# A change to a kernel

A Trainium2 kernel in Tile. Each change is traced through the code before it is run; then its result is given, and at the end why.

## The inputs

From the reference program:

~~~python
D_MODEL = 1024
BATCH = 1
SEQ = 256
DEPTH = 2
PLE_DIM = 256
MIX_WIDTH = 256
N_BRANCH = 4
S5_WIDTH = MIX_WIDTH
S5_GROUP = 16
S5_GROUPS = S5_WIDTH // S5_GROUP
S5_STATE = 64
MLA_HEADS = 4
MLA_NOPE = 64
MLA_ROPE = 32
MLA_V = 64
MLA_Q_LORA = 192
MLA_KV_LORA = 128
Q_BLOCK = 128
HG_HEADS = 4
HG_K = 64
HG_V = 64
HG_CHUNK = 16
RET_HEADS = 4
RET_K = 64
RET_V = 64
RET_CHUNK = 64
D_FF = 3584
N_EXPERTS = 8
TOP_K = 2
D_FF_EXPERT = 3584
MOE_BLOCK = 128
N_DENSE = (DEPTH + 1) // 2
N_MOE = DEPTH // 2
ROPE_BASE = 10000.0
EPS = 1e-5
NEG_INF = -1e30
ALPHA = (2 * DEPTH) ** 0.25
BETA = (8 * DEPTH) ** -0.25
IN_SPLITS = (S5_WIDTH, MLA_Q_LORA, MLA_KV_LORA, MLA_ROPE,
             HG_HEADS * HG_K, HG_HEADS * HG_K, HG_HEADS * HG_V, HG_HEADS * HG_V,
             RET_HEADS * RET_K, RET_HEADS * RET_K, RET_HEADS * RET_V, RET_HEADS * RET_V,
             N_BRANCH * D_MODEL)
D_IN = sum(IN_SPLITS)
kernel_name = 'hybrid_gated_s5_mla_hgrn2_retnet_deepnorm'
~~~

The reference program's inputs, by name, type and shape:

~~~text
x: float32 [1, 256, 1024]
p: float32 [2, 1, 256, 256]
positions: int32 [1, 256]
w_in: float32 [2, 1024, 6752]
s5_a_re: float32 [2, 16, 64]
s5_a_im: float32 [2, 16, 64]
s5_log_dt: float32 [2, 16]
s5_b_re: float32 [2, 16, 64, 16]
s5_b_im: float32 [2, 16, 64, 16]
s5_c_re: float32 [2, 16, 16, 64]
s5_c_im: float32 [2, 16, 16, 64]
s5_d: float32 [2, 256]
s5_w_glu: float32 [2, 256, 256]
mla_q_norm: float32 [2, 192]
mla_kv_norm: float32 [2, 128]
mla_w_uq: float32 [2, 192, 384]
mla_w_ukv: float32 [2, 128, 512]
hg_lb_raw: float32 [2, 256]
hg_norm: float32 [2, 256]
ret_gn_g: float32 [2, 256]
ret_gn_b: float32 [2, 256]
w_branch: float32 [2, 4, 256, 1024]
w_o: float32 [2, 1024, 1024]
ln1_g: float32 [2, 1024]
ln1_b: float32 [2, 1024]
ff_w_gate: float32 [1, 1024, 3584]
ff_w_up: float32 [1, 1024, 3584]
ff_w_down: float32 [1, 3584, 1024]
moe_router: float32 [1, 1024, 8]
moe_w_gate: float32 [1, 8, 1024, 3584]
moe_w_up: float32 [1, 8, 1024, 3584]
moe_w_down: float32 [1, 8, 3584, 1024]
ple_w_gate: float32 [2, 1024, 1024]
ple_w_proj: float32 [2, 256, 1024]
ln2_g: float32 [2, 1024]
ln2_b: float32 [2, 1024]
~~~

## The kernel

This version passes the check below. Parts that the changes do not touch are left out, as marked.

~~~python
import math
from contextlib import ExitStack
import numpy as np
import concourse.bass as bass
import concourse.tile as tile
from concourse import mybir
from concourse._compat import with_exitstack
F32 = mybir.dt.float32
F32R = mybir.dt.float32r
I32 = mybir.dt.int32
U8 = mybir.dt.uint8
U32 = mybir.dt.uint32
AF = mybir.ActivationFunctionType
OP = mybir.AluOpType
PSUM = bass.MemoryType.PSUM
AX = mybir.AxisListType
P = 128
T = 256
NT = 2
D = 1024
KD = D // P
DEPTH = 2
DIN = 6752
FF = 3584
NE = 8
# ... lines 26 to 28 left out
C_E = 0
# ... lines 30 to 70 left out
def split_const(x, bits, n):
    out = []
    for _ in range(n - 1):
# ... lines 74 to 76 left out
        out.append(v)
# ... lines 78 to 81 left out
def tile_trunk(ctx, tc, x, p, positions, w_in, s5_a_re, s5_a_im, s5_log_dt, s5_b_re, s5_b_im, s5_c_re, s5_c_im,
               s5_d, s5_w_glu, mla_q_norm, mla_kv_norm, mla_w_uq, mla_w_ukv, hg_lb_raw, hg_norm,
               ret_gn_g, ret_gn_b, w_branch, w_o, ln1_g, ln1_b, ff_w_gate, ff_w_up, ff_w_down,
               moe_router, moe_w_gate, moe_w_up, moe_w_down, ple_w_gate, ple_w_proj, ln2_g, ln2_b,
               cst_d, msk_d, out, dbg=None, stop=None):
    nc = tc.nc
    V, G_, S, PE = nc.vector, nc.gpsimd, nc.scalar, nc.tensor
    def dr(t, off, ap):
        return bass.AP(tensor=t.tensor, offset=t.offset + off, ap=ap)
# ... lines 91 to 93 left out
    sm = ctx.enter_context(tc.tile_pool(name="sm", bufs=4))
    drp = ctx.enter_context(tc.tile_pool(name="drp", bufs=1, space=bass.MemoryType.DRAM))
    ph = {}
# ... lines 97 to 100 left out
    def mm_bank(name):
        return ps.tile([P, 512], F32, tag="mm", bufs=4, name=name)
    def ax_bank(name):
        return ps.tile([P, 512], F32, tag="ax", bufs=4, name=name)
    def tmp(name, shape=None):
        return ph["tmp"].tile(shape or [P, 512], F32, tag="t2", bufs=ph["t2"], name=name)
    class Stream:
        def __init__(self):
            self.blocks, self.loaded, self.raws = [], 0, {}
            self.pieces, self.split, self.used, self.parts = [], 0, 0, {}
            self.free = [(wp, "raw", RAW_BUFS)] * RAW_BUFS
            self.pair = [((wp, "pair", HL_BUFS), None)] * HL_BUFS
            self.eng = V
        def add(self, key, src, cuts):
            b = len(self.blocks)
            self.blocks.append(src)
            for n, c in enumerate(cuts):
                self.pieces.append((key + (n,), b, c, n == len(cuts) - 1))
# ... lines 119 to 129 left out
        def start(self, n=None, cuts=1):
            for _ in range(len(self.free) if n is None else n):
                self.load(cuts)
        def grow(self, slots):
            self.free += slots
            self.start()
# ... lines 136 to 142 stand in the diff
                src = self.raws[b][0][:, r, c]
                slot = self.pair.pop(0)
                self.pair.append(slot)
                shape = [P, src.shape[1], src.shape[2]]
                n = shape[1] * shape[2]
                if n <= 1024:
                    both = slot[0][0].tile([P, 2] + shape[1:], F32R, tag=slot[0][1], bufs=slot[0][2], name="wparts")
                    hi, lo = both[:, 0], both[:, 1]
                else:
                    hi, lo = (q[0].tile(shape, F32R, tag=q[1], bufs=q[2], name="w" + t) for q, t in zip(slot, ("hi", "lo")))
                S.activation(hi, src, AF.Copy)
                eng = self.eng
                eng.tensor_tensor(lo, src, hi.bitcast(F32), op=OP.subtract)
                self.parts[self.split] = (hi, lo)
                self.split += 1
                if last:
                    self.free.append(self.raws.pop(b)[1])
                    self.load()
        def take(self, *key, further=True):
            assert self.pieces[self.used][0][:-1] == key, (self.pieces[self.used], key)
            self.ahead(self.used + (len(self.pair) if further else 1))
            r = self.parts.pop(self.used)
            self.used += 1
            return r
        def next(self):
            self.ahead(self.used + len(self.pair))
    RAW_BUFS, HL_BUFS, MORE_BUFS = 3, 3, 11
    T2, Y_BUFS = 12, 2
    ws = Stream()
    ALL = slice(None)
    def halves(n, per):
        return [(slice(r, r + per), ALL) for r in range(0, n, per)]
    side = []
    def start_side(gen):
        side.append([gen, 0])
        return side[-1]
# ... lines 179 to 195 left out
    def mm3(o, ah, al, bh, bl, start, stop):
        PE.matmul(o, ah, bh, start=start, stop=False)
        PE.matmul(o, ah, bl, start=False, stop=False)
        PE.matmul(o, al, bh, start=False, stop=stop)
    def rows(t, r0, k, c0, n, ld):
        return dr(t, r0 * ld + c0, [[ld, P], [ld * P, k], [1, n]])
    x_mid = drp.tile([T, D], F32, name="x_mid")
    x_rows = drp.tile([T, D], F32, name="x_rows")
    y_rows = drp.tile([(NE - 1) * P + 1, D], F32, name="y_rows")
    NONE = (NE - 1) * P
    def load_x(i):
        t = act.tile([P, NT, D], F32, tag="x", bufs=1, name="xt")
        for tt in range(NT):
# ... lines 209 to 217 left out
    ident = cst[:, C_E:C_E + P]
# ... lines 219 to 266 left out
    def setup(ready, pad):
# ... lines 268 to 285 left out
        for tt in range(NT):
# ... lines 287 to 305 left out
        S.activation(rcos, angr, AF.Sin, scale=0.5)
        S.activation(stab, thr, AF.Sin)
        S.activation(hh, thr, AF.Sin, scale=0.5)
# ... lines 309 to 322 left out
        V.tensor_scalar(ctab, hh, 1.0, None, op0=OP.add)
# ... lines 324 to 334 left out
        V.tensor_tensor(near, zc, z, op=OP.is_equal)
        V.copy_predicated(em, near, ser)
        yield 1
        nre, nim, den, t1, t2 = (small(n) for n in ("nre", "nim", "den", "t1", "t2"))
        V.tensor_scalar(mag, em, 1.0, None, op0=OP.add)
# ... lines 340 to 388 left out
    def s5_setup(i, s5, pad, bank, turn):
# ... lines 390 to 416 left out
        s5v = [ph["tmp"].tile([P, 8, 4, 32], F32, tag="t4", bufs=ph["t4"], name=n) for n in ("s5vr", "s5vi")]
        w = ph["tmp"].tile([P, 8, 4, 32], F32, tag="t4", bufs=ph["t4"], name="s5w")
# ... lines 419 to 446 left out
        for r in range(2):
            yield from turn()
            for h in range(2):
                tp = bank("vtp")
# ... lines 451 to 482 left out
        s5.update(q=s5q, vt=vt, toep=toep, dec=dec, c=rtc[:, gs, :], s=rts[:, gs, :], d=d_col(i))
    def split_out(hi, lo, src, scale=None):
        if scale is None:
            S.activation(hi, src, AF.Copy)
            V.tensor_sub(lo, src, hi.bitcast(F32))
        else:
            S.activation(hi, src, AF.Copy, scale=scale)
            V.scalar_tensor_tensor(lo, src, scale, hi.bitcast(F32), op0=OP.mult, op1=OP.subtract)
    def new_parts():
        return [act.tile([P, KD, T], F32R, tag=t, bufs=1, name=t) for t in ("xh", "xl")]
    def channel_parts(src, tt, hi, lo):
        tsl = slice(tt * P, tt * P + P)
        for h in range(2):
            tp = ax_bank("xtp")
# ... lines 497 to 500 left out
        G_.tensor_scalar(ap, ap, scale, EPS, op0=OP.mult, op1=OP.add)
        G_.tensor_tensor(ap, ap, mhalf[:, 0:n], op=OP.pow)
    def row_stats(src, tt):
        st = sm.tile([P, 2, 6], F32, tag="st", name="st")
# ... lines 505 to 510 left out
    def normalize(src, tt, mv, gb, dst=None, halves=(0, 1)):
# ... lines 512 to 521 left out
            t = [ph["more"][0].tile([P, 2, 512], F32, tag="ye", bufs=2, name="gb") for _ in range(2)]
# ... lines 523 to 527 left out
    def proj_tok(hi, lo, key, n, name, pieces=4, by_tile=False):
        banks = [mm_bank(name) for _ in range(NT)]
        def products(q, tt, w):
            tsl = slice(tt * P, tt * P + P)
            for r in range(2):
                kk = 2 * q + r
# ... lines 534 to 549 left out
    def proj_feat(hi, lo, key, nf, name):
        banks = [mm_bank(name) for _ in range(nf // 2)]
        per = 8 // nf
        for q in range(KD // per):
            wh, wl = ws.take(*key, q // 2)
            for r in range(per):
                kk = per * q + r
# ... lines 557 to 574 left out
    def s5_mixer(i, up, s5, res):
# ... lines 576 to 594 left out
        V.tensor_tensor_scan(wr, dec, za, 0.0, op0=OP.mult, op1=OP.add)
        yield 1
        V.tensor_tensor_scan(wi, dec, zc_, 0.0, op0=OP.mult, op1=OP.add)
# ... lines 598 to 620 left out
        V.tensor_scalar(y2, y2, 0.044715, 1.0, op0=OP.mult, op1=OP.add)
        V.tensor_mul(y2, y2, ya)
        S.activation(y2, y2, AF.Tanh, scale=math.sqrt(2.0 / math.pi))
        yield 1
        V.scalar_tensor_tensor(ya, y2, 1.0, ya, op0=OP.add, op1=OP.mult)
# ... lines 626 to 643 left out
        S.activation(sg, zps, AF.Tanh, scale=0.5)
# ... lines 645 to 647 left out
        hi, lo = y_parts("ya")
# ... lines 649 to 661 left out
    def tok_to_y(src, name, scale=None):
        tp = ax_bank(name)
# ... lines 664 to 666 left out
        hi, lo = y_parts(name)
# ... lines 668 to 670 left out
        t = ph["tmp"].tile([P, 256], F32, tag="rowb", bufs=3, name=name)
# ... lines 672 to 674 left out
        t = ph["tmp"].tile([P, 256], F32, tag="silu", bufs=2, name=name)
        S.activation(t, ps_ap, AF.Tanh, scale=0.5)
        o = ph["tmp"].tile([P, 256], F32, tag="gate", bufs=4, name=name + "g")
        V.scalar_tensor_tensor(o, t, 1.0, ps_ap, op0=OP.add, op1=OP.mult)
        return o
    def hgrn_in(i, qps, fps):
        own = act.tile([P, 4, 512], F32, tag="pr", bufs=1, name="hg")
# ... lines 682 to 685 left out
        S.activation(th_, qps, AF.Tanh, scale=0.5)
        over = tmp("over")
        V.scalar_tensor_tensor(over, fps, -1.0, xm, op0=OP.mult, op1=OP.subtract)
        V.scalar_tensor_tensor(q, th_, 1.0, qps, op0=OP.add, op1=OP.mult)
        S.activation(e, xm, AF.Exp)
        l1, l2 = tmp("l1"), tmp("l2")
        S.activation(l1, e, AF.Ln, bias=1.0)
# ... lines 693 to 715 left out
    def hgrn_mixer(i, q, k, pm, sm_, late, res):
# ... lines 717 to 721 left out
        bk = heads_scores(f2(k), f2(q), (T0, T1), (T0, T1), "hgd")
        for h in range(2):
            V.tensor_tensor(A[h], bk[h].rearrange("p (l t) -> p l t", l=4), idb, op=OP.mult)
        for j in range(8):
            m = 1 << j
            vw = lambda t: t.rearrange("p (n h m) -> p n h m", h=2, m=m)
            E, X = tmp("hgE"), tmp("hgX")
# ... lines 729 to 742 left out
            if j < 7:
                bk = heads_scores(f2(X), f2(X), (T0, T1), (T0, T1), "hgl")
# ... lines 745 to 747 left out
            else:
                bk = heads_scores(f2(X), f2(X), (T0,), (T1,), "hgo")
                off = [ph["tmp"].tile([P, 2, P], F32, tag="O%d" % h, bufs=1, name="hgO%d" % h) for h in range(2)]
# ... lines 751 to 762 left out
        for tt in range(NT):
# ... lines 764 to 771 left out
        for tt in range(NT):
# ... lines 773 to 790 left out
        V.tensor_tensor(vw(a), src, cos, op=OP.mult)
        V.tensor_tensor(vw(b), src, sin, op=OP.mult)
# ... lines 793 to 796 left out
        for tt in range(NT):
# ... lines 798 to 803 left out
    def ret_mixer(i, rs, late, res):
        yield 2
        rT = ph["tmp"].tile([P, 4, T], F32, tag="t4", bufs=ph["t4"], name="rT")
        for tt in range(NT):
            tp = ax_bank("rtp")
# ... lines 809 to 814 left out
        off = [ph["tmp"].tile([P, 2, P], F32, tag="O%d" % h, bufs=1, name="rO%d" % h) for h in range(2)]
        bk = heads_scores(kT, qT, (T0, T1), (T0, T1), "rs")
# ... lines 817 to 821 left out
        bk = heads_scores(kT, qT, (T0,), (T1,), "ro")
# ... lines 823 to 832 left out
        V.tensor_reduce(mu, o8, axis=AX.X, op=OP.add)
# ... lines 834 to 838 left out
        gbs = [ph["tmp"].tile([P, 256], F32, tag="gateb", bufs=2, name="rgbt") for _ in range(NT)]
        for tt in range(NT):
# ... lines 841 to 848 left out
        for tt in range(NT):
# ... lines 850 to 855 left out
    def mla_mixer(i, cn, res):
        t3 = lambda name, shape: ph["tmp"].tile(shape, F32, tag="t3", bufs=3, name=name)
# ... lines 858 to 864 left out
        for tt in range(NT):
# ... lines 866 to 870 left out
        kpe = ph["tmp"].tile([P, NT, 32], F32, tag="kpe", bufs=1, name="kpe")
        for tt in range(NT):
# ... lines 873 to 876 left out
        for tt in range(NT):
# ... lines 878 to 881 left out
        for tt in range(NT):
# ... lines 883 to 892 left out
        for tt in range(NT):
# ... lines 894 to 904 left out
        for tt in range(NT):
# ... lines 906 to 912 left out
        qT = ph["tmp"].tile([P, 4, T], F32, tag="t4", bufs=ph["t4"], name="mqT")
        kT = ph["tmp"].tile([P, 4, T], F32, tag="t4", bufs=ph["t4"], name="mkT")
        for src, dst in ((qs, qT), (ks, kT)):
            for tt in range(NT):
                tp = ax_bank("mtp")
                for h in range(4):
                    PE.transpose(tp[0:96, h * P:(h + 1) * P], src[:, tt, h, :], ident)
                S.copy(dst[0:96, :, tt * P:tt * P + P], tp[0:96, :].rearrange("p (h t) -> p h t", h=4))
            yield 1
        scale = 96.0 ** -0.5
        rs = sm.tile([P, NT, 4], F32, tag="mrs", bufs=1, name="mrs")
        ob = tmp("mob")
        units = [(0, (0, 1, 2, 3)), (1, (0, 1)), (1, (2, 3))]
        scs = []
        for tt, hs in units:
            n = (tt + 1) * P
            sp = ax_bank("msc")
            for c, h in enumerate(hs):
# ... lines 931 to 934 left out
            V.scalar_tensor_tensor(scv, sp.rearrange("p (c n) -> p c n", n=n), scale,
# ... lines 936 to 938 left out
            for c, h in enumerate(hs):
                S.activation(scv[:, c, :], scv[:, c, :], AF.Exp, bias=mx[:, c:c + 1], accum_out=rs[:, tt, h:h + 1])
            scs.append(sc)
            yield 1
        for (tt, hs), sc in zip(units, scs):
            wt = tmp("mwt")
            tp = ax_bank("mwp")
            for c in range(4):
                PE.transpose(tp[:, c * P:(c + 1) * P], sc[:, c * P:(c + 1) * P], ident)
            S.copy(wt, tp)
            yield 1
            o = ax_bank("mo")
            for c, h in enumerate(hs):
# ... lines 952 to 966 left out
    def plan_ffn(add, units, wg, wu, wd, r_in, r_out):
        last = None
        for e in units:
            for j in range(7):
                for nm, w in (("fg", wg), ("fu", wu)):
                    for h in range(2):
                        add((nm, e, j, h), r_in(w, e, 4 * h, 4, 512 * j, 512), halves(4, 2))
                if last:
# ... lines 975 to 992 stand in the diff
        down()
# ... lines 994 to 999 stand in the diff
            for b in range(KD // a):
                ws.add((key, i, b), rows(w_in, i * D + a * b * P, a, c0, n, DIN), halves(a, per))
        def gate(n, h):
            win(("g", n, h), 2656 + n * D + 512 * h, 512, 2)
        def branch(n):
            ws.add(("br", n, i), rows(w_branch, (i * 4 + n) * 256, 2, 0, D, D), [(ALL, slice(0, 512)), (ALL, slice(512, D))])
        def ple(c):
            ws.add(("pg", i, c), rows(ple_w_gate, i * D, 8, 256 * c, 256, D), halves(8, 4))
        cols_ = {"ig": (1120, 512, 2), "qf": (608, 512, 2), "u": (0, 256, 4), "c": (256, 352, 2), "qk": (1632, 512, 2),
                 "vg": (2144, 512, 2)}
        for q in SEQ[i]:
            if q in cols_:
                win(q, *cols_[q])
# ... lines 1013 to 1016 left out
        for c in range(4):
            ws.add(("wo", i, c), rows(w_o, i * D + 2 * c * P, 2, 0, D, D), halves(2, 1))
        ws.add(("pp", i), rows(ple_w_proj, i * 256, 2, 0, D, D), [(ALL, slice(0, 512)), (ALL, slice(512, D))])
        l = i // 2
        for c in range(4):
            ple(c)
        if i % 2 == 0:
            plan_ffn(ws.add, [0], ff_w_gate, ff_w_up, ff_w_down,
                     lambda w, e, r, k, c, n: rows(w, l * D + r * P, k, c, n, FF),
                     lambda w, e, r, k, c, n: rows(w, l * FF + r * P, k, c, n, D))
# ... lines 1027 to 1033 stand in the diff
            pad = act.tile([P, 2048], F32, tag="x", bufs=1, name="pad")
            yield from setup(ready, pad)
            yield from s5_setup(0, s5, pad, ax_bank, lambda: ())
        def val_gate(key, late, by_tile=False):
            b = proj_tok(xh, xl, key, 512, "pvg", by_tile=by_tile)
            v = tmp("hv", [P, NT, 256])
            g = []
            for tt in range(NT):
                S.copy(v[:, tt, :], b[tt][:, 0:256])
                g.append(silu2(b[tt][:, 256:512], "sg%d" % tt))
            late.update(v=v, g=g)
# ... lines 1045 to 1047 left out
        def sec_ig():
            val_gate(("ig", i), hl, True)
        def sec_qf():
# ... lines 1051 to 1053 left out
            gens[2] = start_side(hgrn_mixer(i, *hgrn_in(i, qf[0], qf[1]), hl, res))
# ... lines 1055 to 1061 left out
            cs = ph["tmp"].tile([P, NT, 352], F32, tag="cs", bufs=1, name="cs")
# ... lines 1063 to 1074 left out
        def gates(n, h):
            pool, tag = ((ph["pool"], "thg"), (act, "pr"), (act, "x"), (act, "pr"))[ORDER.index(n)]
            if h == 0:
                thg[n] = pool.tile([P, KD, T], F32, tag=tag, bufs=1, name="thg")
# ... lines 1079 to 1081 left out
            for b in range(2):
                S.activation(flat(thg[n], 2 * h + b), g[b], AF.Tanh, scale=0.5)
            pump()
            finished()
        parts = []
# ... lines 1087 to 1089 left out
        def branch(n, first=False, last=False):
            drain_side(gens[n], "mixer %d of layer %d" % (n, i))
            y = res[n]
            dump("y%s%d" % ("abcd"[n], i), y[0].bitcast(F32))
            if last:
                parts.extend(new_parts())
            for h in range(2):
                wh, wl = ws.take("br", n, i)
# ... lines 1098 to 1121 left out
        drain_side(gens[ORDER[3]], "mixer %d of layer %d" % (ORDER[3], i))
# ... lines 1123 to 1127 left out
        for tt in range(NT):
# ... lines 1129 to 1134 left out
    def ln_parts(src, add, gb, todo, banks, fill):
        parts = new_parts()
        st = [sm.tile([P, 2, 6], F32, tag="st", name="st") for _ in range(NT)]
# ... lines 1138 to 1166 left out
        with tc.manual_schedule(engines={mybir.EngineType.PE, mybir.EngineType.DVE, mybir.EngineType.Pool}):
            last_products(todo, banks, finish)
        ws.eng = V
        return parts
    def out_proj(i, mh, ml, xt, pj):
# ... lines 1172 to 1177 left out
        for kk in range(KD):
# ... lines 1179 to 1190 left out
        def add(tt, h, b):
            hs = slice(512 * h, 512 * h + 512)
            V.scalar_tensor_tensor(xt[:, tt, hs], xt[:, tt, hs], ALPHA, b, op0=OP.mult, op1=OP.add)
# ... lines 1194 to 1204 left out
        pr = act.tile([P, NT, D], F32, tag="pr", bufs=1, name="pr")
        S.mul(pr, xt, ALPHA)
        return xt, xh, xl, pr
    def ple_quarter(i, c, xh, xl, pj, pr):
        b = mm_bank("ppg")
        w = [ws.take("pg", i, c, further=q == 0) for q in range(2)]
        for tt in range(NT):
            tsl = slice(tt * P, tt * P + P)
            for kk in range(KD):
                wh, wl = w[kk // 4]
                mm3(b[:, tt * T:tt * T + T], xh[:, kk, tsl], xl[:, kk, tsl], wh[:, kk % 4, :], wl[:, kk % 4, :],
                    kk == 0 and tt == 0, kk == KD - 1 and tt == 1)
            pump()
        t = tmp("plt", [P, NT, 256])
        cs = slice(256 * c, 256 * c + 256)
        S.activation(t, b.rearrange("p (a n) -> p a n", a=2), AF.Tanh, scale=0.5)
        V.scalar_tensor_tensor(t, t, 1.0, pj[c], op0=OP.add, op1=OP.mult)
        G_.tensor_tensor(pr[:, :, cs], pr[:, :, cs], t, op=OP.add)
    def ffn(units, nt, before, down_end):
        def up_feat(u, j):
            bk = {}
            hi, lo = u["x"]
            for w in ("fg", "fu"):
                bk[w] = [mm_bank("pff") for _ in range(2)]
                for q in range(4):
                    wh, wl = u["take"](w, j, q // 2)
                    for r in range(2):
                        kk = 2 * q + r
                        for f in range(4):
                            fs = slice(f * P, f * P + P)
                            mm3(bk[w][f // 2][:, (f % 2) * T:(f % 2 + 1) * T], wh[:, r, fs], wl[:, r, fs],
                                hi[:, kk, :], lo[:, kk, :], kk == 0 and f % 2 == 0, kk == KD - 1 and f % 2 == 1)
                    pump()
            h2 = hidden()
            for b in range(2):
                g = tmp("ffg")
                S.activation(g, bk["fg"][b], AF.Silu)
                V.tensor_mul(g, g, bk["fu"][b])
                split_out(*(t[:, 2 * b:2 * b + 2, :].rearrange("p f t -> p (f t)") for t in h2), g)
            return h2, None
        def hidden():
            return [ph["pool"].tile([P, 4, nt * P], F32R, tag="ht" + t, bufs=2, name="ht" + t) for t in "hl"]
        def down(u, j, h2, side_, last):
            if side_:
                drain_side(side_, "turn")
            if j == 0:
                u["acc"] = [[ax_bank("pdn") for _ in range(2)] for _ in range(nt)]
            todo, late = [], 4 if last and nt > 1 else 0
            for c in range(4):
                kk = 4 * j + c
                w = u["take"]("fd", j, c // 2, further=c <= 4 - late)
                if late and c == 0:
                    ws.widen([])
                lh, ll = (t[:, c, :] for t in h2)
                if c >= 4 - late:
                    todo.append(((lh, ll), w, kk == 0, kk == 27))
                    continue
                for tt in range(nt):
                    tsl = slice(tt * P, tt * P + P)
                    for h in range(2):
                        hs = slice(512 * h, 512 * h + 512)
                        mm3(u["acc"][tt][h], lh[:, tsl], ll[:, tsl], w[0][:, 0, hs], w[1][:, 0, hs], kk == 0, kk == 27)
                pump()
            if j == 6:
                down_end(u, todo)
        pending = None
        for n, u in enumerate(units):
            for j in range(7):
                before(n, j)
                now = (u, j) + up_feat(u, j)
                if pending:
                    down(*pending, False)
# ... lines 1277 to 1332 stand in the diff
                before(n, j)
                now = u, j, up(u, j)
                if pending:
                    down(*pending)
                pending = now
        down(*pending)
    def dense(i, xh, xl, pj, pr, gb, s5):
        for c in range(4):
            ple_quarter(i, c, xh, xl, pj, pr)
        res = []
        def add(tt, h, b):
            hs = slice(512 * h, 512 * h + 512)
            V.tensor_add(pr[:, tt, hs], pr[:, tt, hs], b)
        def end(u, todo):
            res.extend(ln_parts(pr, add, gb, todo, u["acc"], [fill0, lambda: drain_side(s5_)]))
        def turn():
            while not ph["spare"]:
                yield 1
        pad = ph["pool"].tile([P, 2, D], F32, tag="gain1", bufs=1, name="pad").rearrange("p a d -> p (a d)")
        s5_ = start_side(s5_setup(i + 1, s5, pad, mm_bank, turn))
        def fill0():
            ph["spare"] = True
            for _ in range(4):
                step_side(s5_)
        ffn([dict(x=(xh, xl), take=lambda w, *k, **kw: ws.take(w, 0, *k, **kw))], NT, lambda n, j: None, end)
        return res
    def router(i):
        l = i // 2
        wr = tmp("wr", [P, KD, NE])
        wrh, wrl = (ph["pool"].tile([P, KD, NE], F32R, tag="wr" + n, bufs=1, name="wr" + n) for n in "hl")
        nc.sync.dma_start(wr, dr(moe_router, l * D * NE, [[NE, P], [NE * P, KD], [1, NE]]))
        split_out(wrh, wrl, wr)
        return wrh, wrl
    def moe(i, xt, xh, xl, pj, pr, wr, more, gains, write):
        l = i // 2
        iota = cst[:, C_IOTA:C_IOTA + P]
        pos, rank, sel, gw = (sm.tile([P, NT, NE], F32, tag=t, bufs=1, name=t) for t in ("pos", "rank", "sel", "gw"))
        nums = sm.tile([P, 2, NT], U32, tag="nums", bufs=1, name="nums")
        cnt = sm.tile([P, 1], I32, tag="cnt", bufs=1, name="cnt")
        def route():
            lg = sm.tile([P, NT, NE], F32, tag="lg", bufs=1, name="lg")
            mx = sm.tile([P, NT], F32, tag="rmx", bufs=1, name="rmx")
            low = cst[:, C_LOW:C_LOW + 64].rearrange("p (e j) -> p e j", e=8)
            lp, lq = ax_bank("lp"), ax_bank("lq")
            for kk in range(KD):
# ... lines 1378 to 1383 stand in the diff
            lj = lg[:, :, None, :].to_broadcast([P, NT, 8, 8])
            le = lg[:, :, :, None].to_broadcast([P, NT, 8, 8])
            ones = tmp("ones")
            G_.memset(ones[:, 0:P], 1.0)
# ... lines 1388 to 1395 left out
            V.tensor_add(c1, c1, c2)
            V.tensor_reduce(rank, c1, axis=AX.X, op=OP.add)
            V.tensor_scalar(sel, rank, 1.5, None, op0=OP.is_lt)
            V.tensor_mul(gw, gw, sel)
# ... lines 1400 to 1406 stand in the diff
            PE.matmul(pp[:, 16:32], ones[:, 0:P], se, start=True, stop=True)
            V.tensor_copy(pos, pp[:, 0:16].rearrange("p (a e) -> p a e", a=2))
            V.tensor_add(pos[:, 1, :], pos[:, 1, :], pp[:, 16:24])
            all_ = sm.tile([P, NE], F32, tag="all", bufs=1, name="all")
# ... lines 1411 to 1415 left out
        def prepare(pcol, scol, wcol, e):
# ... lines 1417 to 1423 left out
            tp = ax_bank("ohp")
            for tt in range(NT):
                PE.matmul(tp[:, 256:258], oh[:, tt, :], wt[:, tt, :], start=tt == 0, stop=tt == 1)
            if e.get("turned"):
# ... lines 1428 to 1433 stand in the diff
            S.copy(e["ws"], tp[:, 256:257])
# ... lines 1435 to 1441 stand in the diff
                both = act.tile([P, 2, KD, P], F32R, tag="xl" if e.get("odd") else "xh", bufs=1, name="ghl")
                gh, gl = both[:, 0], both[:, 1]
            e["x"] = gh, gl
            for k4 in range(2):
                b = ax_bank("gat")
# ... lines 1447 to 1452 stand in the diff
            t = places[place]
            G_.indirect_dma_start(t, None, src[:, :], bass.IndirectOffsetOnAxis(ap=idx, axis=0))
            return t
        def combine(e, parts):
            yield 1
            for tt in range(NT):
                for h, (yh, yl) in enumerate(parts):
                    cb = ax_bank("cmb")
                    PE.matmul(cb, e["ohT"][:, tt * P:tt * P + P], yh, start=True, stop=False)
                    PE.matmul(cb, e["ohT"][:, tt * P:tt * P + P], yl, start=False, stop=True)
                    hs = slice(512 * h, 512 * h + 512)
                    V.tensor_add(pr[:, tt, hs], pr[:, tt, hs], cb)
                    yield 1
        def rest_end(e):
            parts = []
            for h in range(2):
                both = ph["more"][0].tile([P, 2, 512], F32R, tag="ye", bufs=2, name="ye")
                yh, yl = both[:, 0], both[:, 1]
                split_out(yh, yl, e["acc"][0][h], e["ws"])
# ... lines 1472 to 1481 stand in the diff
            for h in range(2):
                nc.gpsimd.dma_start(y_rows[NONE:NONE + 1, 512 * h:512 * h + 512], zero[0:1, :])
            va, vb = (sm.tile([P, NT, NE], F32, tag=t, bufs=1, name=t) for t in ("va", "vb"))
            for e in range(NE - 1):
                V.tensor_scalar(va[:, :, e], pos[:, :, e], float(e * P - NONE), None, op0=OP.add)
            V.memset(va[:, :, NE - 1], 0.0)
# ... lines 1488 to 1491 left out
            for k in range(2):
                V.tensor_scalar(vb, rank, float(k), None, op0=OP.is_equal)
                V.tensor_mul(vb, vb, va)
                f = sm.tile([P, NT], F32, tag="nf", bufs=2, name="nf")
                V.tensor_reduce(f, vb, axis=AX.X, op=OP.add)
# ... lines 1497 to 1505 stand in the diff
                        V.tensor_add(pr[:, tt, hs], pr[:, tt, hs], got[tt][:, hs])
# ... lines 1507 to 1525 stand in the diff
                                      lambda tt: gw[:, tt, e:e + 1], es[e])
        for tt in range(NT):
            nc.gpsimd.dma_start(x_rows[tt * P:(tt + 1) * P, :], xt[:, tt, :])
# ... lines 1529 to 1552 stand in the diff
        with tc.If(many > P):
            rest = sm.tile([P, 3, NT, NE], F32, tag="rest", bufs=1, name="rest")
            V.tensor_scalar(rest[:, 0], pos, -float(P), None, op0=OP.add)
            V.tensor_copy(rest[:, 1], sel)
            V.tensor_copy(rest[:, 2], gw)
            with tc.For_i(0, NE, 1) as ei:
                now = sm.tile([P, 3, NT], F32, tag="now", bufs=1, name="now")
                V.tensor_copy(now, rest[:, :, :, 0])
                nxt = sm.tile([P, 3, NT, NE - 1], F32, tag="nxt", bufs=1, name="nxt")
                V.tensor_copy(nxt, rest[:, :, :, 1:NE])
                V.tensor_copy(rest[:, :, :, 0:NE - 1], nxt)
                more = Stream()
# ... lines 1565 to 1573 stand in the diff
                drain_side(e_["side"])
            for tt in range(NT):
                for h in range(2):
                    V.bn_stats(st[tt][:, h, :], pr[:, tt, 512 * h:512 * h + 512])
            write(pr, st, gb)
    def write(src, st, gb):
        o = act.tile([P, NT, D], F32, tag="xh", bufs=1, name="o")
        mv = [sm.tile([P, 3], F32, tag="mv", name="mv") for _ in range(NT)]
        for tt in range(NT):
            V.bn_aggr(mv[tt][:, 0:2], st[tt])
            rsqrt_eps(mv[tt][:, 1:2], 1.0, 1)
        G_.tensor_scalar(mv[1][:, 2:3], mv[1][:, 0:1], mv[1][:, 1:2], -1.0, op0=OP.mult, op1=OP.mult)
        hs = slice(512, 1024)
        S.activation(o[:, 1, hs], src[:, 1, hs], AF.Identity, scale=mv[1][:, 1:2], bias=mv[1][:, 2:3])
        G_.tensor_tensor(o[:, 1, hs], o[:, 1, hs], gb[0][1], op=OP.mult)
        G_.tensor_tensor(o[:, 1, hs], o[:, 1, hs], gb[1][1], op=OP.add)
        for tt, h in ((0, 0), (0, 1), (1, 0), (1, 1)):
            if (tt, h) != (1, 1):
                normalize(src, tt, mv[tt], gb, o, (h,))
            hs = slice(512 * h, 512 * h + 512)
# ... lines 1594 to 1598 left out
    ws.start(1, 2)
    ws.start(1)
    small_loads(nc.sync)
    ws.start()
    ready, s5 = set(), {}
    xh, xl = new_parts()
    for tt in range(NT):
        channel_parts(x0, tt, xh, xl)
    for i in range(DEPTH):
        last = i == DEPTH - 1
        pool = tc.tile_pool(name="mix%d" % i, bufs=1, reuse_waits="tile")
        tpool = tc.tile_pool(name="tmp%d" % i, bufs=1, reuse_waits="tile", side="right")
        ph.update(pool=pool.__enter__(), tmp=tpool.__enter__(), t2=T2, t4=3, y=Y_BUFS, branches=0, turns=0)
        ph.pop("left", None)
        order = tc.manual_schedule(engines={mybir.EngineType.SP})
        def end():
            if "left" not in ph:
                ph["left"] = 0
                order.__enter__()
                tpool.__exit__(None, None, None)
                if last:
# ... lines 1620 to 1626 stand in the diff
            ph["left"] -= n
        (mh, ml), xt = mixers(i, xh, xl, s5, ready, end)
        assert not side
        order.__exit__(None, None, None)
        if ph["left"]:
# ... lines 1632 to 1638 stand in the diff
        pj = [ph["pool"].tile([P, NT, 256], F32, tag="ht" + "hl"[c % 2], bufs=2, name="pj") for c in range(4)]
        wr = router(i) if i % 2 else None
        xt, xh, xl, pr = out_proj(i, mh, ml, xt, pj)
        dump("x1_%d" % i, xt)
        if i % 2 == 0:
            gb = gain_rows(ln2_g, ln2_b, i, (ph["pool"], "gain2", 1))
            xh, xl = dense(i, xh, xl, pj, pr, gb, s5)
            for tt in range(NT):
                nc.sync.dma_start(x_mid[tt * P:(tt + 1) * P, :], pr[:, tt, :])
        else:
            moe(i, xt, xh, xl, pj, pr, wr, more, lambda: gain_rows(ln2_g, ln2_b, i, ws.free.pop(0)), write)
        dump("x2_%d" % i, pr)
        pool.__exit__(None, None, None)
_INS = ['x', 'p', 'positions', 'w_in', 's5_a_re', 's5_a_im', 's5_log_dt', 's5_b_re', 's5_b_im', 's5_c_re', 's5_c_im',
        's5_d', 's5_w_glu', 'mla_q_norm', 'mla_kv_norm', 'mla_w_uq', 'mla_w_ukv', 'hg_lb_raw', 'hg_norm',
        'ret_gn_g', 'ret_gn_b', 'w_branch', 'w_o', 'ln1_g', 'ln1_b', 'ff_w_gate', 'ff_w_up', 'ff_w_down',
        'moe_router', 'moe_w_gate', 'moe_w_up', 'moe_w_down', 'ple_w_gate', 'ple_w_proj', 'ln2_g', 'ln2_b']
_OUTS = [((1, 256, 1024), 'float32')]
def kernel(**inputs):
# ... lines 1658 to 1664 left out
    consts = dict(zip(("cst", "msk"), const_blocks()))
    for name in _INS + ["cst", "msk"]:
        a = _np.ascontiguousarray(inputs[name] if name in inputs else consts[name])
        arrays[f"in_{name}_dram"] = a
        args.append(nc.dram_tensor(f"in_{name}_dram", a.shape, _mybir.dt.from_np(a.dtype), kind="ExternalInput").ap())
    for i, (shape, dtype) in enumerate(_OUTS):
        dt = _mybir.dt.from_np(_np.dtype(dtype))
        args.append(nc.dram_tensor(f"out_{i}_dram", shape, dt, kind="ExternalOutput").ap())
# ... lines 1673 to 1677 left out
~~~

## The check

Each version is built for the chip and then run in the instruction-level simulator with its race detector on. The run must end, and the outputs must be finite and agree with the reference within bounds. A version can fail by a data race, a semaphore race, a deadlock, NaN or inf, wrong values, a read of memory that it has not written, or a refusal by the build. The simulator fills memory that was never written with NaN and refuses most reads of bytes that still belong to an earlier tile. Tile gives a tile its slot at its first write; tiles of one tag take their slots in the order in which the code first writes them, while other ready work may be reordered; a deadlock over slots is found when the kernel is built. The race detector takes semaphore waits and drains, with what follows from them, as order. Queue order serves between TensorE's matmuls and transposes, except in the row-tile case below; on another engine it does not order a compute instruction's write after an earlier compute instruction's read, whatever the distance. It also counts as data races, when nothing orders them, two engines on one PSUM bank and 32-partition quadrant, reads included; two matmuls from different row tiles of one tiling mode into one bank and quadrant; and two Pool instructions in which different Q7 cores both read or both write the same 16 partitions, the cores being counted from each operand's start partition. A wait on an engine's compute instruction covers its earlier compute instructions. Most reads of SBUF or PSUM bytes last written under another tensor's name are refused, padding included.

## Change 1, to the kernel above

~~~diff
--- before.py
+++ after.py
@@ -136,7 +136,7 @@
         def widen(self, slots):
             self.pair = [q for q in self.pair if q[0][0] is wp] + [(q, None) for q in slots]
         def double(self, slots):
-            self.pair = [(q[0], m) for q, m in zip(self.pair, slots)]
+            self.pair = [(q[0], m) for q, m in zip(self.pair + [(slots[0], None)], slots)]
         def ahead(self, upto):
             while self.split < min(upto, len(self.pieces)):
                 key, b, (r, c), last = self.pieces[self.split]
@@ -975,18 +975,23 @@
                     plan_down(add, wd, r_out, *last)
                 last = e, j
         plan_down(add, wd, r_out, *last)
-    FE, PAIRS = 896, ((0, 3), (3, 7), (7, 10), (10, 14))
-    def plan_experts(add, units, wg, wu, wd, r_in, r_out, per=2):
+    STEPS = (2, 2, 2, 1)
+    def plan_experts(add, units, wg, wu, wd, r_in, r_out, per=1):
         last = None
+        of = lambda r: (r,) if per > 1 else ()
         def down():
             e, j = last
-            for c in range(*PAIRS[j]):
-                add(("fd", e, c), r_out(wd, e, 2 * c, 2, 0, D), halves(2, per))
+            for c in range(4 * j, 4 * j + 2 * STEPS[j]):
+                for r in range(per):
+                    add(("fd", e, c) + of(r), r_out(wd, e, 2 * c + r, 2 // per), [(ALL, ALL)])
         for e in units:
-            for j in range(4):
+            for j, n in enumerate(STEPS):
+                k = 4 // n
                 for nm, w in (("fg", wg), ("fu", wu)):
-                    for q in range(4):
-                        add((nm, e, j, q), r_in(w, e, 2 * q, 2, FE * j, FE), halves(2, per))
+                    for q in range(KD // k):
+                        for r in range(per):
+                            add((nm, e, j, q) + of(r), r_in(w, e, k * q + k // per * r, k // per, D * j, 512 * n),
+                                [(ALL, ALL)])
                 if last:
                     down()
                 last = e, j
@@ -994,6 +999,8 @@
     def plan_down(add, wd, r_out, e, j):
         for c in range(2):
             add(("fd", e, j, c), r_out(wd, e, 4 * j + 2 * c, 2, 0, D), halves(2, 1))
+    def down_rows(t, r0, c, n):
+        return dr(t, (r0 + 512 * (c // 4) + c % 4) * D, [[4 * D, P], [D, n], [1, D]])
     def plan(i):
         def win(key, c0, n, per):
             a = 4 if n > 256 else 8
@@ -1027,7 +1034,7 @@
         else:
             plan_experts(ws.add, range(NE), moe_w_gate, moe_w_up, moe_w_down,
                      lambda w, e, r, k, c, n: rows(w, (l * NE + e) * D + r * P, k, c, n, FF),
-                     lambda w, e, r, k, c, n: rows(w, (l * NE + e) * FF + r * P, k, c, n, D))
+                     lambda w, e, c, n: down_rows(w, (l * NE + e) * FF, c, n))
     def mixers(i, xh, xl, s5, ready, end):
         res, hl, rl = {}, {}, {}
         def prepare_s5():
@@ -1277,56 +1284,60 @@
                 pending = now
         down(*pending, True)
     def experts(units, before, down_end):
-        def pair(u, *key):
-            if u.get("per") == 1:
-                return [[t[:, 0] for t in u["take"](*key)] for _ in range(2)]
-            w = u["take"](*key)
-            return [[t[:, r] for t in w] for r in range(2)]
+        def block(u, n, *key):
+            per = u.get("per", 1)
+            parts = [u["take"](*key, *((r,) if per > 1 else ())) for r in range(per)]
+            return [[t[:, r] for t in w] for w in parts for r in range(n // per)]
         def up(u, j):
             bk = {}
             hi, lo = u["x"]
-            cols_ = [slice(FE // 2 * h, FE // 2 * (h + 1)) for h in range(2)]
+            n = STEPS[j]
+            k = 4 // n
+            g = [ph["pool"].tile([P, 4, P], F32, tag="ffg", bufs=3, name="ffg") for _ in range(n)]
+            turned = lambda b: b.rearrange("t (p c) -> t c p", c=4)
             for w in ("fg", "fu"):
-                bk[w] = [mm_bank("pff")[:, 0:FE // 2] for _ in range(2)]
-                for q in range(4):
-                    ab = pair(u, w, j, q)
-                    for h in range(2):
-                        for r in range(2):
-                            kk = 2 * q + r
-                            mm3(bk[w][h], hi[:, kk, :], lo[:, kk, :], *(t[:, cols_[h]] for t in ab[r]),
+                bk[w] = [mm_bank("pff") for _ in range(n)]
+                for q in range(KD // k):
+                    ab = block(u, k, w, j, q)
+                    for h in range(n):
+                        for r in range(k):
+                            kk = k * q + r
+                            mm3(bk[w][h], hi[:, kk, :], lo[:, kk, :], *(t[:, 512 * h:512 * h + 512] for t in ab[r]),
                                 kk == 0, kk == KD - 1)
+                    if (w, q) == ("fu", 0):
+                        for h in range(n):
+                            S.activation(g[h], turned(bk["fg"][h]), AF.Silu)
                     pump()
-            g = tmp("ffg", [P, FE])
-            for h in range(2):
-                S.activation(g[:, cols_[h]], bk["fg"][h], AF.Silu)
-                V.tensor_mul(g[:, cols_[h]], g[:, cols_[h]], bk["fu"][h])
             def turn():
-                yield 1
-                h2 = [ph["pool"].tile([P, 7, P], F32R, tag="ht" + t, bufs=2, name="ht" + t) for t in "hl"]
-                u.setdefault("h", {})[j] = h2
-                for a, n in ((0, 4), (4, 3)):
+                for h in range(n):
+                    V.tensor_tensor(g[h], g[h], turned(bk["fu"][h]), op=OP.mult)
+                    yield 1
+                for h in range(n):
                     tp = ax_bank("ftp")
-                    for c in range(n):
-                        PE.transpose(tp[:, c * P:(c + 1) * P], g[:, (a + c) * P:(a + c + 1) * P], ident)
-                    split_out(*(t[:, a:a + n, :].rearrange("p c t -> p (c t)") for t in h2), tp[:, 0:n * P])
+                    for c in range(4):
+                        PE.transpose(tp[:, c * P:(c + 1) * P], g[h][:, c, :], ident)
+                    yield 1
+                    h2 = [ph["pool"].tile([P, 4, P], F32R, tag="ht" + t, bufs=2, name="ht" + t) for t in "hl"]
+                    u.setdefault("h", {})[2 * j + h] = h2
+                    split_out(*(t.rearrange("p c t -> p (c t)") for t in h2), tp)
             return start_side(turn())
         def down(u, j, side_):
             drain_side(side_, "turn")
             if j == 0:
                 u["acc"] = [[ax_bank("pdn") for _ in range(2)]]
-            for c in range(*PAIRS[j]):
-                ab = pair(u, "fd", c)
+            for c in range(4 * j, 4 * j + 2 * STEPS[j]):
+                ab = block(u, 2, "fd", c)
                 for h in range(2):
                     hs = slice(512 * h, 512 * h + 512)
                     for r in range(2):
                         kk = 2 * c + r
-                        lh, ll = (t[:, kk % 7, :] for t in u["h"][kk // 7])
+                        lh, ll = (t[:, kk % 4, :] for t in u["h"][kk // 4])
                         mm3(u["acc"][0][h], lh, ll, *(t[:, hs] for t in ab[r]), kk == 0, kk == 27)
                     if c == 13 and u.get("final"):
-                        u["final"](h)
+                        u["scale"](h)
                 pump()
-            if j == 3 and not u.get("final"):
-                down_end(u)
+            if j == 3:
+                (u.get("final") or down_end)(u)
         pending = None
         for n, u in enumerate(units):
             for j in range(4):
@@ -1378,6 +1389,7 @@
                 mm3(lp[0:8, 0:T], wr[0][:, kk, :], wr[1][:, kk, :], xh[:, kk, :], xl[:, kk, :], kk == 0, kk == KD - 1)
             lgt = tmp("lgt")
             S.copy(lgt[0:8, 0:T], lp[0:8, 0:T])
+            yield 1
             for tt in range(NT):
                 PE.transpose(lq[:, 8 * tt:8 * tt + 8], lgt[0:8, tt * P:tt * P + P], ident[0:8, 0:8])
             V.tensor_copy(lg, lq[:, 0:16].rearrange("p (a e) -> p a e", a=2))
@@ -1400,7 +1412,7 @@
             V.tensor_reduce(mx, gw, axis=AX.X, op=OP.add)
             V.reciprocal(mx, mx)
             V.tensor_tensor(gw, gw, mx[:, :, None].to_broadcast([P, NT, NE]), op=OP.mult)
-            yield 2
+            yield 1
             pp = ax_bank("pp")
             se = sel.rearrange("p a e -> p (a e)")
             PE.matmul(pp[:, 0:16], cst[:, C_L:C_L + P], se, start=True, stop=True)
@@ -1428,6 +1440,7 @@
                 e["ohT"] = ohT = ph["pool"].tile([P, T], F32R, tag="ohT", bufs=1, name="ohT")
                 for tt in range(NT):
                     PE.transpose(tp[:, tt * P:tt * P + P], oh[:, tt, :], ident)
+            yield 1
             idx = sm.tile([P, 1], U32, tag="idx", bufs=2, name="idx")
             V.tensor_copy(idx, tp[:, 257:258])
             e["ws"] = sm.tile([P, 1], F32, tag="ws", bufs=2, name="ws")
@@ -1435,7 +1448,7 @@
             xg = rows_of(x_rows, idx, e.get("place", 0), "xg")
             if e.get("turned"):
                 S.copy(ohT, tp[:, 0:256])
-            yield 3 if e.get("first") else 5
+            yield 3 if e.get("first") else 6
             if e.get("first"):
                 gh, gl = (ph["more"][0].tile([P, KD, P], F32R, tag="ye", bufs=2, name="g" + t) for t in "hl")
             else:
@@ -1447,6 +1460,7 @@
                 for k in range(4):
                     ks = slice((4 * k4 + k) * P, (4 * k4 + k + 1) * P)
                     PE.transpose(b[:, k * P:(k + 1) * P], xg[:, ks], ident)
+                yield 1
                 split_out(*(t[:, 4 * k4:4 * k4 + 4, :].rearrange("p k t -> p (k t)") for t in (gh, gl)), b)
                 yield 1
         def rows_of(src, idx, place, name):
@@ -1472,10 +1486,13 @@
                 parts.append((yh, yl))
             e["side"] = start_side(combine(e, parts))
         def down_end(e):
-            y = ph["more"][0].tile([P, D], F32, tag="ye", bufs=2, name="ye")
-            for h in range(2):
-                S.activation(y[:, 512 * h:512 * h + 512], e["acc"][0][h], AF.Copy, scale=e["ws"])
-            nc.scalar.dma_start(y_rows[e["n"] * P:(e["n"] + 1) * P, :], y)
+            def store():
+                y = ph["more"][0].tile([P, D], F32, tag="ye", bufs=2, name="ye")
+                for h in range(2):
+                    S.activation(y[:, 512 * h:512 * h + 512], e["acc"][0][h], AF.Copy, scale=e["ws"])
+                    yield 1
+                nc.scalar.dma_start(y_rows[e["n"] * P:(e["n"] + 1) * P, :], y)
+            start_side(store())
         def numbers():
             zero = tmp("zero")
             G_.memset(zero[0:1, :], 0.0)
@@ -1497,9 +1514,10 @@
                 V.tensor_copy(nums[:, k, :], f)
                 yield 1
         def collect():
+            yield 3
             for k in range(2):
                 got = [rows_of(y_rows, nums[:, k, tt:tt + 1], tt, "yg") for tt in range(NT)]
-                yield 6
+                yield 8
                 for tt in range(NT):
                     for h in range(2):
                         hs = slice(512 * h, 512 * h + 512)
@@ -1507,19 +1525,21 @@
                         yield 1
         def first_rows():
             yield from route()
-            yield 1
             yield from prep(0)
         st = [sm.tile([P, 2, 6], F32, tag="st", name="st") for _ in range(NT)]
-        def final(h):
-            e, hs = es[-1], slice(512 * h, 512 * h + 512)
+        ye = []
+        def scale(h):
+            ye.append(tmp("yef"))
+            S.activation(ye[h], es[-1]["acc"][0][h], AF.Copy, scale=es[-1]["ws"])
+        def final(e):
             drain_side(state["c"], "rows of the others")
-            y = tmp("yef")
-            S.activation(y, e["acc"][0][h], AF.Copy, scale=e["ws"])
-            for tt in range(NT):
-                cb = ax_bank("cmb")
-                PE.matmul(cb, e["ohT"][:, tt * P:tt * P + P].bitcast(F32), y, start=True, stop=True)
-                V.tensor_add(pr[:, tt, hs], pr[:, tt, hs], cb)
-                V.bn_stats(st[tt][:, h, :], pr[:, tt, hs])
+            for h in range(2):
+                hs = slice(512 * h, 512 * h + 512)
+                for tt in range(NT):
+                    cb = ax_bank("cmb")
+                    PE.matmul(cb, e["ohT"][:, tt * P:tt * P + P].bitcast(F32), ye[h], start=True, stop=True)
+                    V.tensor_add(pr[:, tt, hs], pr[:, tt, hs], cb)
+                    V.bn_stats(st[tt][:, h, :], pr[:, tt, hs])
         es = [dict(n=e, first=e == 0, odd=e % 2, turned=e == NE - 1, place=e % 2, take=lambda w, *k, e=e, **kw: ws.take(w, e, *k, **kw)) for e in range(NE)]
         def prep(e):
             return prepare(lambda tt: pos[:, tt, e:e + 1], lambda tt: sel[:, tt, e:e + 1],
@@ -1529,24 +1549,27 @@
         both_ = act.tile([P, NT, D], F32, tag="x", bufs=1, name="rows")
         places = [both_[:, n, :] for n in range(2)]
         state = {"p": start_side(first_rows())}
+        order = tc.manual_schedule(engines={mybir.EngineType.PE, mybir.EngineType.DVE, mybir.EngineType.Activation})
+        order.__enter__()
         step_side(state["p"])
         ple_quarter(i, 0, xh, xl, pj, pr)
         ple_quarter(i, 1, xh, xl, pj, pr)
         ws.widen([])
-        ws.double([more] * HL_BUFS)
+        ws.double([more] * (HL_BUFS + 1))
         ple_quarter(i, 2, xh, xl, pj, pr)
         ple_quarter(i, 3, xh, xl, pj, pr)
         def before(e, j):
             if j == 0:
                 drain_side(state["p"], "preparation of %d" % e)
-            if j == 2 and e + 1 < NE:
+            if j == 1 and e + 1 < NE:
                 state["p"] = start_side(prep(e + 1))
-            if (e, j) == (1, 1):
+            if (e, j) == (1, 0):
                 start_side(numbers())
             if (e, j) == (NE - 1, 1):
                 state["c"] = start_side(collect())
-        es[-1]["final"] = final
+        es[-1].update(scale=scale, final=final)
         experts(es, before, down_end)
+        order.__exit__(None, None, None)
         gb = gains()
         write(pr, st, gb)
         many = nc.values_load(cnt[0:1, 0:1], min_val=0, max_val=T)
@@ -1565,9 +1588,12 @@
                 def blk(w, e, r0, k, c0, n):
                     v = w[l, bass.ds(ei, 1)].rearrange("o (a p) n -> p (o a) n", p=P)
                     return v[:, r0:r0 + k, c0:c0 + n]
-                plan_experts(more.add, [0], moe_w_gate, moe_w_up, moe_w_down, blk, blk, 1)
+                def blk_down(w, e, c, n):
+                    v = w[l, bass.ds(ei, 1)].rearrange("o (a c) n -> a (o c) n", c=4)
+                    return v[P * (c // 4):P * (c // 4 + 1), c % 4:c % 4 + 1, :]
+                plan_experts(more.add, [0], moe_w_gate, moe_w_up, moe_w_down, blk, blk_down, 2)
                 more.start()
-                e_ = dict(turned=True, per=1, take=lambda w, *k, **kw: more.take(w, 0, *k, **kw))
+                e_ = dict(turned=True, per=2, take=lambda w, *k, **kw: more.take(w, 0, *k, **kw))
                 drain_side(start_side(prepare(lambda tt: now[:, 0, tt:tt + 1], lambda tt: now[:, 1, tt:tt + 1],
                                               lambda tt: now[:, 2, tt:tt + 1], e_)))
                 experts([e_], lambda n, j: None, rest_end)
@@ -1620,7 +1646,7 @@
                     mix_pool.__exit__(None, None, None)
                     more_pool = ctx.enter_context(tc.tile_pool(name="more", bufs=1, reuse_waits="tile", side="right"))
                     ph["more"] = more_pool, "more", MORE_BUFS
-                    ph["left"] = MORE_BUFS - 3
+                    ph["left"] = MORE_BUFS - 5
                     ph["gb1"] = gain_rows(ln1_g, ln1_b, i, None)
             n = min(ph["left"], 2)
             ws.grow([ph["more"]] * n if n else [])
@@ -1632,7 +1658,7 @@
             ws.grow([ph["more"]] * ph["left"])
         pool.__exit__(None, None, None)
         pool = tc.tile_pool(name="ffn%d" % i, bufs=1, reuse_waits="tile")
-        ph.update(pool=pool.__enter__(), t2=4 - last, t4=3, y=0, spare=False)
+        ph.update(pool=pool.__enter__(), t2=4, t4=3, y=0, spare=False)
         ph["tmp"] = ph["pool"]
         more = ph["more"] if last else (ph["pool"], "more", 2)
         ws.widen([more] * 2)
~~~

### Trace

**1. Inventory.**
- `double`: pair list grows from 3 to 4 entries; the fourth is (more, more).
- `plan_experts`: hidden columns in steps 1024/1024/1024/512, one piece per block, `per` inverted; new `down_rows`.
- `experts`: new tag `ffg` (bufs 3), `ht` tiles now [P,4,P], `turned` views, mm/ax banks, `scale`/`final`.
- `route`, `prepare`, `collect`: moved yields.
- `down_end`: becomes a side generator `store`.
- `moe`: `manual_schedule` on PE, DVE and Activation; changed start points of side work.
- Rest loop: `blk_down`, `per=2`.
- `left` becomes MORE_BUFS-5; t2 becomes 4.

**2. Do hidden features match the down rows?** `turned` sends column 4p+c to [c, p]. Transposing `g[h][:, c, :]` puts feature 512(2j+h)+4p+c on partition p. `down_rows` for kk starts at row 512*(kk//4)+kk%4 with partition step 4 rows.
- First, c=0: kk 0,1 give rows 4p and 4p+1.
- Middle, c=7: kk 14,15 give 512*3+4p+2 and +3, with `u["h"][3]` from j=1, h=1.
- Last, c=13: kk 26,27 give 512*6+4p+2 and +3, with `u["h"][6]` from j=3, h=0.

All agree. Stop is at kk==27.

**3. Up shapes.** n=2: k=2, four blocks [P,2,1024], kk=2q+r. n=1: k=4, two blocks [P,4,512], columns 3072..3583, kk=4q+r up to 7. Both are 2048 floats, 8 KiB, the size the down blocks already had. Since 2048>1024, `hi` and `lo` take separate slots, so entry 4 needs its second member; `double` supplies it.

**4. Does tag `more` (11) still suffice?** Six raw blocks are grown. Doubled pairs hold four `lo` plus one `hi`, which is 5; 6+5=11. While widening is in force, two pairs use it: 8.

**5. Transition inside `ple`, now with fixed Activation order.** Let u be the first `pg` piece. Quarter 1 leaves split at u+7, with u+4..u+6 outstanding. Quarter 2 asks for u+8, so one extra piece is split. From the widening, wo and pp give 10 pieces before u. With 2 pieces already split at the widening, u+4..u+6 sit on w2, m0, m1 and the next is w0; with 3 they sit on w1, w2, m0 and the filtered list again begins at w0. Free in both cases. Pieces u+8 and u+9 take w1 and w2, whose holders have been read by quarter 2. Tag `more` then holds 6 raw, at most two old pairs and two `lo`: 10.

**6. Could fixed order deadlock on weight slots?** In the main path `block` takes one piece, then issues its matmuls. `ahead(used+4)` reuses the slot of piece used-1, whose matmuls precede it in the code. That closes it.

**7. mm banks (4).** At j=0 fg takes 2, fu takes 2. fg is read at ("fu",0). In up(1) the new fg takes those two; the new fu needs the multiplies of turn(0). Four pumps pass in fg; the first two emit them, if a pump steps each side once (`pump` is left out). At j=3 fg has only two pumps, but turn(2) was already pumped four times in down(1). No PE instruction waits for later code.

**8. `ffg` (3).** Up(1) writes two while turn(0) may hold two. The fourth tile needs `g[0]` of turn 0 released. Pump 3 emits its transposes, before the write after four pumps. For j=3 one tile is added to at most two. Next j=0 adds two to one. It fits.

**9. `ht` (2 per tag).** Turn(j) runs inside down(j-1). Pumps 1 and 2 multiply, 3 transposes, 4 splits. The first split reuses h[2(j-1)], read by the loop's first two c, already issued. The second split comes after the whole down. For turn(3) inside down(2) the split is at pump 3, after c=8,9 read h[4]. `pj` shares the tags and is last read in quarter 3, earlier.

**10. ax banks (4).** acc holds 2, one `ftp` is held over a yield, and one `ohp` or `gat` is held over a yield: 4. New acc is first written in down(e+1,0), after up(e+1,1), whose eight pumps have emitted both copies of `store`.

**11. `ws` has bufs=2 and `prep(e+1)` now starts at j==1. Is ws(e-1) still needed?** `store(e-1)` starts at the end of down(e-1,3), before `before(e,1)`. Pumps 1 and 2 read ws(e-1). `prep` passes its new `yield 1` before `S.copy(e["ws"], ...)`, so it writes no earlier than pump 2, behind the older side. The order inside `pump` is not printed; start order supports this.

**12. `store` against `collect`.** store(6) starts in down(6,3); collect at (7,1). Store issues its DMA at pump 3; `yield 3` puts the first gather at pump 4. `y_rows` is a tracked tile, so the gather waits. `ye` (2): expert 0's gh/gl readers are all issued before the first store. `ghl` alternates xh and xl, with readers one expert old.

**13. `final`.** `scale` reads each acc half after its kk==27 matmul. Two `yef` of four t2 slots are held. `drain_side(state["c"])` puts the collect adds before the last bn_stats, as those statistics require.

**14. Operands and space.** The multiply has one PSUM input and an SBUF output; Activation reads PSUM fp32 with a stride of 4, aligned. Bytes per partition: t2 10752→8192, ht 14336→8192, ffg +6144: smaller by 2560.

**15. Rest loop.** per=2 gives [P,1,1024] and [P,2,512], 1024 each, so `both`. Keys carry r on both sides. Two takes precede the matmuls with three pairs; the fourth piece waits for PE only, and Activation is outside the manual order there, so no cycle. `blk_down` slices [128a, c%4], matching `down_rows`. It merges `(o c)` where o has size 1; strides FF*D and 4*D do not chain, unlike the older `(o a)`. Whether a size-1 dim merges freely is not shown. It remains a doubt.

**16. Weighing.** No wrong index, missing wait or slot cycle is found. The riskiest access is the ws/bank reuse under fixed order, closed by `store` being started before `prep(e+1)` together with the `yield 1` ahead of the ws copy. Residual risks are the size-1 merge and the unseen `pump`. The version is expected to pass.

Verdict before the run: it passes the check (chance of passing: 75 in 100).

### Result

The version passed the check. It also gave the right result on a Trainium2 chip.

## Why change 1 passed

A near version produced NaN or inf:

~~~text
NonfiniteError: y_rows_74 has 14336 nan elements, 10.9375% of the runs that the gather moves
~~~

From that version to this one:

~~~diff
--- before.py
+++ after.py
@@ -1515,4 +1515,5 @@
                 yield 1
         def collect():
+            yield 3
             for k in range(2):
                 got = [rows_of(y_rows, nums[:, k, tt:tt + 1], tt, "yg") for tt in range(NT)]
~~~

The easiest place to break was `collect()`, whose first act, but for the added `yield 3`, is the gather of `y_rows`. The change turned `down_end` into the side generator `store()`, started at the end of `down` for expert 6, step 3. That runs after `up(7, 0)` and just before `before(7, 1)` starts `collect()`. `store()` yields after each half, so its DMA to `y_rows` is issued on its third turn. Without `yield 3` the gather is issued on the first turn, ahead of that write in the code. Tile makes a read wait only for writes already issued, so the gather reads rows not yet written. With `yield 3` it comes on the fourth turn, if `pump` counts as its callers suggest (its lines are left out).

The near version's message fits: a gather moves 128 × 1024 = 131072 elements, and 14336 are 10.9375% of them, exactly 14 rows. Those are likely tokens routed to expert 6. The message names neither the call nor the expert. That gather order follows code order comes from the code and Tile's tracking; the message supports it.

The trace in hindsight. The forecast was right. Step 12 decided it: "Store issues its DMA at pump 3; `yield 3` puts the first gather at pump 4" is the order whose absence gave NaN. Step 12's `so the gather waits` holds only because the write is issued first. Step 16 ranked the reuse of `ws` and banks as riskiest, and passed over this gather. Steps 7 to 12 rest on `pump`, which is left out; step 11 says that its order is supported by start order only. The build settles the doubt of step 15 over the merge of the size-1 dimension in `blk_down`: it was accepted. Whether the branch under `many > P` was run is not shown.

To carry over. When a store is moved into a generator that yields before its DMA, count the turns to the first reader in any other generator started near it. A read issued before the write gets no wait from Tile.
